# A change to a kernel

A Trainium2 kernel in raw Bass. Each change is traced through the code before it is run; then its result is given, and at the end why.

## The inputs

From the reference program:

~~~python
D_MODEL = 1024
BATCH = 1
SEQ = 256
DEPTH = 2
PLE_DIM = 256
Q_BLOCK = 128
RNN_WIDTH = 512
RNN_BLOCKS = 8
CONV_WIDTH = 4
LRU_C = 8.0
DSA_HEADS = 8
DSA_HEAD_DIM = 64
IDX_HEADS = 4
IDX_DIM = 64
DSA_TOPK_MAX = 256
MLA_HEADS = 16
MLA_Q_LORA = 512
MLA_KV_LORA = 256
MLA_NOPE = 64
MLA_ROPE = 32
MLA_V = 64
ROPE_BASE = 10000.0
D_FF = 4 * D_MODEL
DN_ALPHA = (2 * DEPTH) ** 0.25
DN_BETA = (8 * DEPTH) ** -0.25
LN_EPS = 1e-5
RMS_EPS = 1e-6
N_EVEN = (DEPTH + 1) // 2
N_ODD = DEPTH // 2
EVEN_SPLITS = (RNN_WIDTH, RNN_WIDTH, DSA_HEADS * DSA_HEAD_DIM, DSA_HEAD_DIM, DSA_HEAD_DIM,
               IDX_HEADS * IDX_DIM, IDX_DIM, IDX_HEADS)
EVEN_IN = sum(EVEN_SPLITS)
EVEN_MIX = RNN_WIDTH + DSA_HEADS * DSA_HEAD_DIM
MLA_DOWN = MLA_Q_LORA + MLA_KV_LORA + MLA_ROPE
MLA_MIX = MLA_HEADS * MLA_V
MIX_WIDTH = D_MODEL // 2
RET_HEAD_DIM = 128
RET_HEADS = MIX_WIDTH // RET_HEAD_DIM
RET_CHUNK = 128
RWKV_HEAD_DIM = 64
RWKV_HEADS = MIX_WIDTH // RWKV_HEAD_DIM
AAA_LORA = 64
def setup_inputs(seed=0):
    out = dict(first_inputs(seed))
    for name, value in second_inputs(seed + 1).items():
        if name != "x":
            out[name + "_2"] = value
    return out
def setup_inputs(seed=0):
    import zlib
    import numpy as np
    out = dict(_drawn_inputs(seed))
    spreads = {}
    factors = {'hy_conv_b': 5.038,
     'hy_ga_b': 8.0,
     'hy_gx_b': 8.0,
     'mla_q_norm': 8.0,
     'mla_kv_norm': 8.0,
     'norm1_g_2': 3.151,
     'norm2_g_2': 3.28,
     'final_norm_g_2': 8.563,
     'b_gate_2': 8.0,
     'ret_gn_g_2': 8.0,
     'rwkv_k_k_2': 32.28,
     'rwkv_k_a_2': 4.115,
     'rwkv_gn_g_2': 31.327,
     'b_router_group_2': 7.672,
     'b_router_expert_2': 14.646}
    for name, (base, spread) in spreads.items():
        noise = np.random.default_rng([zlib.crc32(name.encode()), seed]).standard_normal(out[name].shape)
        drawn = base * np.exp(spread * noise) if base else spread * noise
        out[name] = __import__('jax').numpy.asarray(drawn.astype(out[name].dtype))
    for name, factor in factors.items():
        out[name] = (out[name] * factor).astype(out[name].dtype)
    return out
~~~

## The kernel

This version passes the check below. Parts that the changes do not touch are left out, as marked.

~~~python
import math
from contextlib import ExitStack
import numpy as np
import concourse.bass as bass
from concourse import mybir
from concourse.alu_op_type import AluOpType as ALU
ACT = mybir.ActivationFunctionType
AX = mybir.AxisListType
F32 = mybir.dt.float32
I32 = mybir.dt.int32
P = 128
D = 1024
# ... lines 13 to 26 left out
N_EXP = N_GROUP * PER_GROUP
# ... lines 28 to 32 left out
GROUP = 4
N_ROUND = N_EXP // GROUP
GROUP_CHUNKS = 12
MOE_CHUNKS = N_ROUND * GROUP_CHUNKS
CHUNK_SLOTS = (1, 4, 5, 6, 7, 8, 3, 2, 0)
N_CHUNK_SLOTS = len(CHUNK_SLOTS)
WIDE_ROWS = (4, 4, 2)
SPREAD_CHUNK = 9
SLOTS = 4
# ... lines 42 to 63 left out
    put("dist", dist)
    freq = (np.float32(10000.0) ** (-np.arange(0, ROPE, 2, dtype=np.float32) / ROPE)).astype(np.float32)
    ang = (t.astype(np.float32)[None, :] * freq[:, None]).astype(np.float32)
    put("rope_cos", np.concatenate([np.cos(ang)] * 8))
    put("rope_sin", np.concatenate([-np.sin(ang), np.sin(ang)] * 4))
    put("causal", (dist >= 0).astype(np.float32))
    put("noncausal", np.where(dist >= 0, 0.0, -BIG))
    inv = (np.float32(10000.0) ** (-np.arange(64, dtype=np.float32) / np.float32(64))).astype(np.float32)
    put("inv_freq", np.concatenate([inv, inv])[:, None])
    put("sin_sign", np.where(p < 64, -1.0, 1.0)[:, None])
    lg = np.log1p(-np.exp2(-5.0 - np.arange(RET_H)))
    rel = p[None, :] - p[:, None]
    put("ret_decay_in", np.stack([np.where(rel >= 0, np.exp(g * np.maximum(rel, 0)), 0.0) for g in lg], 1)
        .reshape(P, -1) * P ** -0.5)
    put("ret_decay_k", np.stack([np.exp(g * (P - 1 - p)) for g in lg], 1) * P ** -0.5)
    put("ret_decay_q", np.stack([np.broadcast_to(np.exp(g * (p + 1.0))[None, :], (P, P)) for g in lg], 1)
        .reshape(P, -1))
    put("before", (p[:, None] < p[None, :]).astype(np.float32))
    put("upto", (p[:, None] <= p[None, :]).astype(np.float32))
    put("same16", (p[:, None] // 16 == p[None, :] // 16).astype(np.float32))
    put("eye16", (p[:, None] % 16 == np.arange(16)[None, :]).astype(np.float32))
    w = np.arange(32)
    put("low32", ((w[None, :] // 16 == (p[:, None] // 16) % 2) & (w[None, :] % 16 < p[:, None] % 16)).astype(np.float32))
    levels = []
    for b in (16, 32, 64):
        t_, s_ = p[:, None], p[None, :]
        levels.append(((s_ // (2 * b) == t_ // (2 * b)) & ((t_ // b) % 2 == 1) & ((s_ // b) % 2 == 0)))
    put("levels", np.concatenate(levels, 1).astype(np.float32))
    put("ramp", np.broadcast_to(np.arange(1, CAP + 1, dtype=np.float32), (P, CAP)))
    put("first4", np.broadcast_to(np.arange(4, 0, -1.0), (P, 4)))
    put("by8", (p[:, None] // 8 == np.arange(16)[None, :]).astype(np.float32))
    put("in8", (p[:, None] % 8 == np.arange(8)[None, :]).astype(np.float32))
    put("eps", np.full((P, 1), 1e-6))
    return np.ascontiguousarray(np.concatenate(cols, 1), dtype=np.float32), at
CONST, CONST_AT = constant_table()
TWO_PI = (6.28125, 0.0019350051879882812, 3.019915981956753e-07)
def h8(ap):
    return ap.rearrange("p (h d) -> p h d", h=8)
VECTORS = []
for _l in range(DEPTH):
    for _n in ("ln1_g", "ln1_b", "ln2_g", "ln2_b"):
        VECTORS.append((f"{_n}{_l}", KT, _n, _l))
VECTORS += [(f"conv_w{i}", 4, "hy_conv_w", (0, i)) for i in range(4)]
VECTORS += [("conv_b", 4, "hy_conv_b", 0), ("ga_b", 4, "hy_ga_b", 0), ("gx_b", 4, "hy_gx_b", 0),
            ("lam", 4, "hy_lambda", 0), ("q_norm", 4, "mla_q_norm", 0), ("kv_norm", 2, "mla_kv_norm", 0),
            ("c", KT, "c_2", 0), ("final_g", KT, "final_norm_g_2", None)]
for _l in range(DEPTH):
    VECTORS += [(f"norm1_g{_l}", KT, "norm1_g_2", _l), (f"norm2_g{_l}", KT, "norm2_g_2", _l),
                (f"b_ada{_l}", 48, "b_ada_2", _l), (f"b_gate{_l}", 24, "b_gate_2", _l),
                (f"ret_gn{_l}", 4, "ret_gn_g_2", _l), (f"mu{_l}", 14, "rwkv_mu_2", _l),
                (f"w0{_l}", 4, "rwkv_w0_2", _l), (f"a0{_l}", 4, "rwkv_a0_2", _l),
                (f"k_k{_l}", 4, "rwkv_k_k_2", _l), (f"k_a{_l}", 4, "rwkv_k_a_2", _l),
                (f"r_k{_l}", 4, "rwkv_r_k_2", _l), (f"rw_gn{_l}", 4, "rwkv_gn_g_2", _l)]
    VECTORS += [(f"cw{_l}{i}", 4, "conv_w_2", (_l, i)) for i in range(3)]
VEC_AT, _n = {}, 0
for _v in VECTORS:
    VEC_AT[_v[0]] = (_n, _v[1])
    _n += _v[1]
N_VEC = _n
STREAM = [("hy_in", (0, 1), 2), ("hy_out", (2, 3), 1)]
for _l in range(DEPTH):
    if _l == 1:
        STREAM += [("mla_down", (0, 1), 1), ("mla_uq", (2, 3), 1), ("mla_ukv", (0,), 1), ("mla_out", (2, 3), 1)]
# ... lines 127 to 132 stand in the diff
    for s in _slots:
        _uses[s] += _times
CHUNK_AT, _uses = {}, [0] * N_CHUNK_SLOTS
# ... lines 136 to 142 stand in the diff
for _l in range(DEPTH):
    if _l == 1:
        BANK_USES += [("mla_down", 4), ("mla_qr", 3), ("mla_rope", 3), ("mla_uq", 3), ("mla_k", 4), ("mla_v", 2),
                      ("mla", 8 * 2)]
    BANK_USES += [(f"p_in{_l}", 2), (("hy_out", "mla_out")[_l], 4), (f"ple_proj{_l}", 4), (f"mlp{_l}", 16),
                  (f"ple_gate{_l}", 4), (f"ada{_l}", 3), (f"ada_t{_l}", 3)]
for _l in range(DEPTH):
    BANK_USES += [(f"lora{_l}", 6), (f"kk_sum{_l}", 2), (f"rw_v{_l}", 2), (f"bonus{_l}", 2), (f"rw_bk{_l}", 2),
                  (f"mx{_l}", 8)]
    for _j in range(15):
        BANK_USES += [(f"step{_l}_{_j}", 1)]
        if 5 <= _j < 9:
            BANK_USES += [(f"rot{_l}_{_j - 5}", 1)]
        if _j == 10:
            BANK_USES += [(f"ret_v{_l}", 2)]
        if _j == 11:
            BANK_USES += [(f"ret_k{_l}", 1)]
        if _j == 12:
            BANK_USES += [(f"ret_s{_l}", 2)]
        if _j == 13:
            BANK_USES += [(f"ret_state{_l}", 1)]
    BANK_USES += [(f"turn{_l}", 4), (f"lev{_l}_0", 12), (f"lev{_l}_1", 12), (f"lev{_l}_2", 8), (f"ret_y{_l}", 2),
                  (f"nrr{_l}_0", 6), (f"ret_t{_l}", 2), (f"nrr{_l}_1", 6), (f"rec{_l}_0", 4), (f"rec{_l}_1", 3),
                  (f"rw_t{_l}", 1), (f"rconst{_l}", 1), (f"rw_u{_l}", 1),
                  (f"raw{_l}", 1), (f"sq_sum{_l}", 1), (f"logits{_l}", 1), (f"tok{_l}", 4)]
    BANK_USES += [(f"places{_l}", 1)]
BANK_USES += [("x_out", 4)]
BLOCK_ORDER = (7, 5, 4, 6, 0, 1, 2, 3, 8, 9, 10)
N_IN_PAIRS, N_GATE_PAIRS = 21, 12
CONV_PAIR, RET_PAIR, RW_PAIR, OUT_PAIR, OVER_PAIR, ROW_PAIR, PAIRS = 33, 37, 41, 45, 49, 50, 51
LAST_PAIR = [2 * q + 1 for q in range(10)] + [20] + [22 + 2 * q for q in range(6)] + [36, 40, 44, 46]
BANK_AT, _n = {}, 0
for _name, _k in BANK_USES:
    BANK_AT[_name] = _n
    _n += _k
SQUARES = (23, 29)
LAST_PAIRS = (2, 3, 0, 1)
def product_done(l, g, kind):
    return MOE_CHUNKS * l + GROUP_CHUNKS * g + 4 * (kind + 1)
class Count:
    def __init__(self):
        self.own, self.seen = 0, {}
    def up(self):
        self.own += 1
        return self.own
    def nxt(self, name, k=1):
        self.seen[name] = self.seen.get(name, 0) + k
        return self.seen[name]
def filled(n, i=0):
    return i + (n // BANKS + 1)
def emptied(n, i=0):
    return i + n // BANKS
def in_tiles(p):
    t = 4 * BLOCK_ORDER[p // 2] + 2 * (p % 2)
    return slice(t, t + 2)
def pair_after(l, p):
    n = PAIRS * l + p
    return n % BANKS, n // BANKS + 1
def loaded(u, i=0):
    return i * 16 + 16 * (u + 1)
KEYS = (slice(0, P), slice(P, P + S))
N_KEYS = P + S
def build(nc, a, out):
    with ExitStack() as ctx:
        def sb(name, shape, dt=F32):
            return ctx.enter_context(nc.sbuf_tensor(name, shape, dt))
# ... lines 209 to 249 left out
        names = [
# ... lines 251 to 260 left out
            "assigned", "over_found", "over_known", "sel_ready", "selw_ready", "xs_full", "xs_read_v", "xs_read_a", "swt_full", "swt_read",
            "chunk_used", "gu_read", "ht_full", "ht_read", "y_read_v", "y_read_a", "scattered",
            "x_new_layer", "out_stored", "vec_chain", "act_chain", "pool_chain"]
        sems = {n: ctx.enter_context(nc.semaphore(n)) for n in names}
# ... lines 265 to 268 left out
        slot_full = [ctx.enter_context(nc.semaphore(f"slot_full{s}")) for s in range(SLOTS)]
        chunk_full = [ctx.enter_context(nc.semaphore(f"chunk_full{s}")) for s in range(N_CHUNK_SLOTS)]
# ... lines 271 to 343 left out
        def _(sp):
# ... lines 345 to 347 left out
            def stream(name, srcs, per_bank, between=None):
                slots = SLOT_AT[name]
                times = [t for n_, _, t in STREAM if n_ == name][0]
                def body(i):
                    for j, (s, u) in enumerate(slots):
                        kind, k, stride = per_bank[j]
# ... lines 354 to 356 left out
                        else:
                            if kind == "bank":
# ... lines 359 to 362 left out
                        for dst, src in srcs(i, j):
                            sp.dma_start(dst, src).then_inc(slot_full[s], 16)
# ... lines 365 to 373 left out
                for j, (s, _) in enumerate(slots):
                    kind, k, stride = per_bank[j]
                    if kind == "bank":
# ... lines 377 to 384 left out
            def lin8(name, w):
                stream(name, lambda i, j: [(ring[SLOT_AT[name][j][0]][:].rearrange("p (k n) -> p k n", k=KT),
# ... lines 387 to 392 left out
            sp.dma_start(*hy_block(0, 1536, 1988)).then_inc(slot_full[0], 16)
            sp.dma_start(vec[:], a["vectors"]).then_inc(sems["inputs_loaded"], 16)
            sp.dma_start(const[:, P:], a["const"][:, P:]).then_inc(sems["inputs_loaded"], 16)
            sp.dma_start(*hy_block(1, 0, 512)).then_inc(slot_full[1], 16)
# ... lines 397 to 399 left out
            sp.dma_start(*hy_block(0, 512, 1024)).then_inc(slot_full[0], 16)
            n = BANK_AT["hy_xr"] + 1
            sp.wait_ge(bank_full[n % BANKS], filled(n))
            sp.dma_start(*hy_block(1, 1024, 1536)).then_inc(slot_full[1], 16)
# ... lines 404 to 406 left out
            def mlp(l):
                w1, w2 = a["mlp_w1"][l], a["mlp_w2"][l]
                nm = f"mlp{l}"
                def src(i, j):
                    c, is_down = j // 2, j % 2
                    s = SLOT_AT[nm][j][0]
# ... lines 413 to 446 left out
            stream("mla_uq", lambda i, j: [(ring[2 + j][:, 0:3072].rearrange("p (k n) -> p k n", k=4),
                                            uq[:, j * 768:(j + 1) * 768].rearrange("(k p) n -> p k n", p=P))],
                   [("bank", 0, 1), ("bank", 2, 1)])
            sp.wait_ge(*released[0])
            sp.dma_start(ring[0][:].rearrange("p (k n) -> p k n", k=2),
                         a["mla_w_ukv"][0].rearrange("(k p) n -> p k n", p=P)).then_inc(slot_full[0], 16)
            released[0] = (sems["part_full"], 4)
            lin8("mla_out", a["mla_w_out"][0])
            load_p(1)
            ple_proj(1)
            mlp(1)
            sp.wait_ge(bank_full[(BANK_AT["ple_proj1"] + 3) % BANKS], filled(BANK_AT["ple_proj1"] + 3))
            sp.dma_start(posi, a["positions_2"].to_broadcast([P, S])).then_inc(sems["pos_loaded"], 16)
            for l in range(DEPTH):
                def weights(q):
                    s = 3 if q in (17, 19) or (q % 2 and q < 17) else 2
                    if q < 2:
                        sp.wait_ge(*released[s])
                    else:
                        b, full = pair_after(l, LAST_PAIR[q - 2])
                        sp.wait_ge(dense_full[b], full)
                    if q < 10:
                        c = 512 * BLOCK_ORDER[q]
                        src, dst = a["w_in_2"][l][:, c:c + 512], ring[s][:, :].rearrange("p (k n) -> p k n", k=KT)
                    elif q == 10:
                        src, dst = a["w_in_2"][l][:, 5120:5376], ring[s][:, 0:2048].rearrange("p (k n) -> p k n", k=KT)
                    elif q < 17:
                        c = 512 * (q - 11)
                        src, dst = a["w_gate_2"][l][:, c:c + 512], ring[s][:, :].rearrange("p (k n) -> p k n", k=KT)
                    elif q < 20:
                        src, dst = a["w_branch_2"][l, (2, 0, 1)[q - 17]], ring[s][:, :].rearrange("p (k n) -> p k n", k=4)
                    else:
                        src, dst = a["w_o_2"][l][:, 0:512], ring[s][:, :].rearrange("p (k n) -> p k n", k=KT)
                    sp.dma_start(dst, src.rearrange("(k p) n -> p k n", p=P)).then_inc(slot_full[s], 16)
                weights(0)
                weights(1)
                last_small = BANK_AT["rg_gates"] + 3 if l == 0 else BANK_AT["raw0"]
                sp.wait_ge(bank_full[last_small % BANKS], filled(last_small))
                sp.dma_start(small_w[0:64, 0:512], a["rwkv_w_lora_2"][l]).then_inc(sems["small_loaded"], 16)
                sp.dma_start(small_w[64:128, 0:512], a["rwkv_a_lora_2"][l]).then_inc(sems["small_loaded"], 16)
                sp.dma_start(small_w[:, 512:1024], a["rwkv_g_lora_2"][l]).then_inc(sems["small_loaded"], 16)
                for q in range(2, 5):
                    weights(q)
                sp.wait_ge(bank_full[(BANK_AT[f"lora{l}"] + 5) % BANKS], filled(BANK_AT[f"lora{l}"] + 5))
                sp.dma_start(small_w[:, 0:288].rearrange("p (k n) -> p k n", k=KT)[:, :, 0:4],
                             a["w_router_group_2"][l].rearrange("(k p) n -> p k n", p=P)).then_inc(sems["small_loaded"], 16)
                sp.dma_start(small_w[:, 0:288].rearrange("p (k n) -> p k n", k=KT)[:, :, 4:36],
                             a["w_router_expert_2"][l].rearrange("(k p) n -> p k n", p=P)).then_inc(sems["small_loaded"], 16)
                sp.dma_start(small_w[0:1, 288:292], a["b_router_group_2"][l:l + 1]).then_inc(sems["small_loaded"], 16)
                sp.dma_start(small_w[0:1, 292:324], a["b_router_expert_2"][l:l + 1]).then_inc(sems["small_loaded"], 16)
                for q in range(5, 21):
                    weights(q)
                sp.wait_ge(sems["branch_done"], l + 1)
                sp.dma_start(ring[0][:, :].rearrange("p (k n) -> p k n", k=KT),
                             a["w_o_2"][l][:, 512:1024].rearrange("(k p) n -> p k n", p=P)).then_inc(slot_full[0], 16)
                wg, wu, wdn = a["w_exp_gate_2"][l], a["w_exp_up_2"][l], a["w_exp_down_2"][l]
                def load_chunk(c):
                    g, j = divmod(c, GROUP_CHUNKS)
                    kind, j = divmod(j, 4)
                    w = (wg, wu, wdn)[kind][GROUP * g:GROUP * (g + 1)].rearrange("e (p k) n -> p e k n", p=P)
                    s, _ = CHUNK_AT[l, c]
                    if kind == 2 and g == N_ROUND - 1:
                        w = wdn[N_EXP - GROUP:].rearrange("e (k p) n -> p e k n", p=P)
# ... lines 510 to 522 stand in the diff
                    t, h = divmod(j, 2)
                    k = WIDE_ROWS[kind]
                    if c == SPREAD_CHUNK:
                        sp.dma_start(chunk_slot[s].rearrange("p (e k n) -> p e k n", e=2, k=k)[:, 1, 1, :],
                                     w[:, 3, 1, :]).then_inc(chunk_full[s], 16)
                        return
                    sp.dma_start(chunk_slot[s].rearrange("p (e k n) -> p e k n", e=2, k=k),
                                 w[:, 2 * h:2 * (h + 1), k * t:k * (t + 1), :]).then_inc(chunk_full[s], 16)
                c0 = MOE_CHUNKS * l
                slot_free = {}
                slot_free[1] = slot_free[4] = slot_free[5] = (sems["branch_done"], l + 1)
                slot_free[6] = slot_free[7] = slot_free[8] = (sems["merged"], l + 1)
                for s, p_ in ((3, RW_PAIR + 3), (2, OUT_PAIR + 1), (0, OUT_PAIR + 3)):
                    b, full = pair_after(l, p_)
                    slot_free[s] = (dense_full[b], full)
                for c in range(MOE_CHUNKS - GROUP_CHUNKS):
                    if c < N_CHUNK_SLOTS:
                        sp.wait_ge(*slot_free[CHUNK_AT[l, c][0]])
                    else:
                        sp.wait_ge(sems["chunk_used"], c0 + c - N_CHUNK_SLOTS + 1)
                    load_chunk(c)
                    if c == SPREAD_CHUNK - 1:
                        sp.wait_ge(sems["assigned"], l + 1)
                        s, _ = CHUNK_AT[l, c]
                        w = wdn[2:4].rearrange("e (p k) n -> p e k n", p=P)
                        for (e, kk), place in SPREAD.items():
                            sp.dma_start(place, w[:, e - 2, kk, :]).then_inc(chunk_full[s], 16)
                sp.wait_ge(sems["over_known"], L.nxt("over_known"))
                with nc.sync.If(nc.sync.value_load(flag[0:1, 0:1], min_val=0, max_val=2 * S) > 0):
                    sp.wait_ge(sems["chunk_used"], MOE_CHUNKS * (l + 1) - GROUP_CHUNKS)
                    F_ = spill[l]
                    def spill_block(j, e):
                        w = (wg, wu, wdn)[j][bass.ds(e, 1)]
                        sp.dma_start(ring[1 + j][:].rearrange("p (k n) -> p k n", k=(KT, KT, 4)[j]),
                                     w.rearrange("o (k p) n -> p (o k) n" if j == 2 else "o (p k) n -> p (o k) n", p=P)).then_inc(
                            F_[f"spill_slot{j}"], 16)
                    for j in range(3):
                        spill_block(j, 0)
                    with nc.sync.Fori(1, N_EXP) as e:
                        sp.wait_ge(F_["spill_full"], e * 4)
                        spill_block(0, e)
                        spill_block(1, e)
                        sp.wait_ge(F_["spill_down"], e)
                        spill_block(2, e)
                    sp.wait_ge(F_["spill_down"], N_EXP)
                for c in range(MOE_CHUNKS - GROUP_CHUNKS, MOE_CHUNKS):
                    sp.wait_ge(sems["chunk_used"], c0 + c - N_CHUNK_SLOTS + 1)
                    load_chunk(c)
                for c in range(MOE_CHUNKS - N_CHUNK_SLOTS, MOE_CHUNKS):
                    s, _ = CHUNK_AT[l, c]
                    if s < SLOTS:
                        released[s] = (sems["chunk_used"], c0 + c + 1)
            for b in range(4):
                sp.wait_ge(bank_read[b], filled(out_use(b)))
                sp.dma_start(out[0, (b % 2) * P:(b % 2 + 1) * P, OUT_COLS[b // 2]], out_rows(b)).then_inc(sems["out_stored"], 16)
            sp.wait_ge(sems["out_stored"], 64)
        @block.tensor
        def _(pe):
            L = Count()
            mm = nc.tensor.matmul
            used = [0]
            def mul(o, lhsT, rhs, first=True, last=True, **kw):
                return mm(o, lhsT=lhsT, rhs=rhs, start=first, stop=last, **kw)
# ... lines 586 to 599 left out
            def lin8(name, rhs, w=S, ready=None):
                n0, slots = BANK_AT[name], SLOT_AT[name]
                times = [t for n_, _, t in STREAM if n_ == name][0]
                def body(i):
                    for b, (s, u) in enumerate(slots):
                        pe.wait_ge(slot_full[s], loaded(u, i))
# ... lines 606 to 648 left out
            def down(W, src, last_too, fresh=False):
                for kk in range(4):
                    if kk % last_too == 0:
                        yield kk
                    for m in range(KT):
                        ins = mul(acc[m // 2][:, (m % 2) * S:(m % 2 + 1) * S], W[:, kk, m * P:(m + 1) * P],
                                  src(kk), fresh and kk == 0 and m % 2 == 0, False, skip_group_check=True)
# ... lines 656 to 672 left out
            pe.wait_ge(slot_full[0], loaded(0))
# ... lines 674 to 703 left out
            pe.wait_ge(slot_full[1], loaded(0))
            for j in range(2):
                hy_pair(BANK_AT["hy_xr"] + j, slot(1, KT), 2 * j)
            pe.wait_ge(slot_full[0], loaded(1))
# ... lines 708 to 721 left out
            pe.wait_ge(slot_full[1], loaded(1))
# ... lines 723 to 773 left out
            def hy_out_half(j, o, tiles, fresh):
                s, u = SLOT_AT["hy_out"][j // 2]
                pe.wait_ge(slot_full[s], loaded(u))
# ... lines 777 to 808 left out
            def ffn_and_ple(l, mixer):
                last = BANK_AT[mixer] + 3
                norm_of_sum((bank_read[last % BANKS], filled(last)))
                s, u = SLOT_AT[f"ple_proj{l}"][0]
                pe.wait_ge(slot_full[s], loaded(u))
# ... lines 814 to 821 left out
                n0, slots = BANK_AT[nm], SLOT_AT[nm]
                base = L.seen.get("ff_act", 0)
                ready = normed(KT)
                def hidden(i):
                    for c in range(2):
                        s, u = slots[2 * c]
                        pe.wait_ge(slot_full[s], loaded(u, i))
# ... lines 829 to 834 left out
                        pe.wait_ge(slot_full[s], loaded(u, i))
                        for kk in down(slot(s, 4), lambda kk: FF[:, 4 * c + kk, :], 2, isinstance(i, int) and c == 0):
                            pe.wait_ge(sems["ff_act"], i * 4 + (base + 2 * c + kk // 2 + 1))
# ... lines 838 to 867 left out
            (s0, u0), (s1, u1) = SLOT_AT["mla_down"]
            pe.wait_ge(slot_full[s0], loaded(u0))
# ... lines 870 to 874 left out
            pe.wait_ge(slot_full[s1], loaded(u1))
# ... lines 876 to 893 left out
            def q_columns(head, c0, c1):
                b, h = divmod(head, 8)
                return lambda k: slot(SLOT_AT["mla_uq"][b][0], 4, 768)[:, k, 96 * h + c0:96 * h + c1]
# ... lines 897 to 902 left out
            for b, (s, u) in enumerate(SLOT_AT["mla_uq"]):
                pe.wait_ge(slot_full[s], loaded(u))
# ... lines 905 to 918 left out
            s, u = SLOT_AT["mla_ukv"][0]
            pe.wait_ge(slot_full[s], loaded(u))
# ... lines 921 to 961 left out
            for l in range(DEPTH):
# ... lines 963 to 970 left out
                def dense_half(i):
# ... lines 972 to 974 left out
                    even, odd = SLOT_AT[f"mid_even{l}"][0][1], SLOT_AT[f"mid_odd{l}"][0][1]
# ... lines 976 to 999 left out
                    if h == 0:
                        if first:
                            if s == 0:
                                u = SLOT_AT[f"w_o_tail{l}"][0][1]
# ... lines 1004 to 1007 left out
                            pe.wait_ge(slot_full[s], loaded(u))
# ... lines 1009 to 1290 left out
                r0 = N_ROUND * l
                def first_gather(p):
                    for h in range(2):
                        k = 2 * p + h
                        for tt in range(TT):
                            ins = mul(bank[2 + p % 2][:, h * P:(h + 1) * P], HTOK[:, tt * D + k * P:tt * D + (k + 1) * P], sel(SEL, 0, tt),
                                      tt == 0, tt == TT - 1)
                    ins.then_inc(sems["xs_full"], 1)
                def gather(g):
                    pe.wait_ge(sems["sel_ready"], r0 + g + 1)
                    for k in range(KT):
                        for tt in range(TT):
                            ins = mul(bank[2 + k // 4][:, (k % 4) * P:(k % 4 + 1) * P],
                                      HTOK[:, tt * D + k * P:tt * D + (k + 1) * P], sel(SEL, g, tt), tt == 0, tt == TT - 1)
                        if k % 4 == 3:
                            ins.then_inc(sems["xs_full"], 1)
                def chunk(g, kind, j):
                    s, full = CHUNK_AT[l, GROUP_CHUNKS * g + 4 * kind + j]
                    pe.wait_ge(chunk_full[s], full)
                    return chunk_slot[s].rearrange("p (e k n) -> p e k n", e=2, k=WIDE_ROWS[kind])
                def rows(e):
                    return slice(e * CAP, (e + 1) * CAP)
                def first_gate_product(j):
                    s, full = CHUNK_AT[l, j]
                    pe.wait_ge(chunk_full[s], full)
                    W = chunk_slot[s].rearrange("p (e k n) -> p e k n", e=GROUP, k=2)
                    for kk in range(2):
                        k = 2 * j + kk
                        for e in range(GROUP):
                            ins = mul(bank[0][rows(e), :], XS[:, k * P + e * CAP:k * P + (e + 1) * CAP], W[:, e, kk, :],
                                      k == 0, k == KT - 1)
                    ins.then_inc(sems["chunk_used"], 1)
                def gate_or_up(g, kind, t):
                    W = [chunk(g, kind, 2 * t), chunk(g, kind, 2 * t + 1)]
                    for kk in range(4):
                        k = 4 * t + kk
                        for e in range(GROUP):
                            ins = mul(bank[kind][rows(e), :], XS[:, k * P + e * CAP:k * P + (e + 1) * CAP], W[e // 2][:, e % 2, kk, :],
                                      k == 0, k == KT - 1)
                    ins.then_inc(sems["chunk_used"], 2)
                def down_product(g, t):
                    W = [chunk(g, 2, 2 * t), chunk(g, 2, 2 * t + 1)]
                    spread = GROUP_CHUNKS * g + 8 + 2 * t + 1 == SPREAD_CHUNK
                    for kk in range(2):
                        k = 2 * t + kk
                        for b in range(2):
                            for e in range(GROUP):
                                ins = mul(bank[2 + b][rows(e), :], HE[:, k * P + e * CAP:k * P + (e + 1) * CAP],
                                          (SPREAD[e, kk] if spread and (e, kk) in SPREAD else W[e // 2][:, e % 2, kk, :])[:, b * 512:(b + 1) * 512],
                                          k == 0, k == 3)
                    ins.then_inc(sems["chunk_used"], 2)
                def whole(g, kind, e):
                    s, full = CHUNK_AT[l, GROUP_CHUNKS * g + 4 * kind + e]
                    pe.wait_ge(chunk_full[s], full)
                    return chunk_slot[s].rearrange("p (k n) -> p k n", k=2 * WIDE_ROWS[kind])
                def whole_gate_or_up(g, kind):
                    for e0 in (0, 2):
                        W = [whole(g, kind, e) for e in (e0, e0 + 1)]
                        for k in range(KT):
                            for e in (e0, e0 + 1):
                                ins = mul(bank[kind][rows(e), :], XS[:, k * P + e * CAP:k * P + (e + 1) * CAP], W[e - e0][:, k, :],
                                          k == 0, k == KT - 1)
                        ins.then_inc(sems["chunk_used"], 2)
                def whole_down(g):
                    for e0 in (0, 2):
                        W = [whole(g, 2, e) for e in (e0, e0 + 1)]
                        for k in range(4):
                            for b in range(2):
                                for e in (e0, e0 + 1):
                                    ins = mul(bank[2 + b][rows(e), :], HE[:, k * P + e * CAP:k * P + (e + 1) * CAP],
                                              W[e - e0][:, k, b * 512:(b + 1) * 512], k == 0, k == 3)
                        ins.then_inc(sems["chunk_used"], 2)
                def last_down(j):
# ... lines 1364 to 1377 stand in the diff
                    pe.wait_ge(sems["y_read_a"], (N_ROUND + 3) * l + N_ROUND + j)
                    for m in (2 * q, 2 * q + 1):
                        ins = mul(acc[q][:, (m % 2) * S:(m % 2 + 1) * S], YE[:, m * P:(m + 1) * P], SWT, False, False,
                                  skip_group_check=True)
                    ins.then_inc(sems["scattered"], 1)
                def scatter(g):
                    pe.wait_ge(sems["swt_read"], r0 + g + 1)
                    pe.wait_ge(sems["y_read_v"], (N_ROUND - 1) * l + g + 1)
                    pe.wait_ge(sems["y_read_a"], (N_ROUND + 3) * l + g + 1)
                    for m in range(KT):
                        ins = mul(acc[m // 2][:, (m % 2) * S:(m % 2 + 1) * S], YE[:, m * P:(m + 1) * P], SWT,
                                  g == 0 and m % 2 == 0, False, skip_group_check=True)
                def gate(g):
                    x = (N_ROUND + 1) * l + g + 2
                    scatter(g - 1)
                    pe.wait_ge(sems["xs_read_v"], x)
                    pe.wait_ge(sems["xs_read_a"], x)
                    whole_gate_or_up(g, 0)
                def first_gate():
# ... lines 1397 to 1408 stand in the diff
                    first_gather(3)
                    pe.wait_ge(sems["xs_read_v"], x + 2)
                    first_gate_product(2)
                    pe.wait_ge(sems["router_w"], L.nxt("router_w"))
                    b, full = pair_after(l, ROW_PAIR)
                    for tt in range(TT):
                        ins = nc.tensor.transpose(acc[b][0:N_EXP, tt * P:(tt + 1) * P], sm[:, W3 + tt * 32:W3 + (tt + 1) * 32], C("ident"))
                    ins.then_inc(dense_full[b], 1)
                    pe.wait_ge(sems["xs_read_a"], x + 2)
                    first_gate_product(3)
                def spill_products():
                    pe.wait_ge(sems["over_known"], L.nxt("over_known"))
                    with nc.tensor.If(nc.tensor.value_load(flag[0:1, 0:1], min_val=0, max_val=2 * S) > 0):
                        F_ = spill[l]
                        pe.wait_ge(sems["swt_read"], r0 + N_ROUND - 1)
                        pe.wait_ge(sems["y_read_v"], (N_ROUND - 1) * (l + 1))
                        pe.wait_ge(sems["y_read_a"], (N_ROUND + 3) * l + N_ROUND - 1)
                        for f in range(4):
                            for h in range(2):
                                for tt in range(TT):
                                    ins = nc.tensor.transpose(bank[f][:, h * S + tt * P:h * S + (tt + 1) * P],
                                                              HTOK[:, tt * D + (2 * f + h) * P:tt * D + (2 * f + h + 1) * P], C("ident"))
                            ins.then_inc(F_["spill_turned"], 1)
                        pe.wait_ge(F_["spill_x"], 4)
                        def spill_expert(e):
                            for j in range(2):
                                pe.wait_ge(F_[f"spill_slot{j}"], e * 16 + 16)
                            Wg, Wu = slot(1, KT), slot(2, KT)
                            for f in range(4):
                                if not isinstance(e, int):
                                    pe.wait_ge(F_["spill_read"], e * 4 + (f - 3))
                                for h in range(2):
                                    for k in range(KT):
                                        ins = mul(bank[f][:, h * S:(h + 1) * S], (Wg, Wu)[h][:, k, f * P:(f + 1) * P], HSP[:, k, :],
                                                  k == 0, k == KT - 1)
                                ins.then_inc(F_["spill_full"], 1)
                            pe.wait_ge(F_["spill_slot2"], e * 16 + 16)
                            W = slot(3, 4)
                            for kk in range(4):
                                pe.wait_ge(F_["spill_h"], e * 4 + (kk + 1))
                                for m in range(KT):
                                    ins = mul(acc[m // 2][:, (m % 2) * S:(m % 2 + 1) * S], W[:, kk, m * P:(m + 1) * P], FF[:, kk, :],
                                              False, False, skip_group_check=True)
                            ins.then_inc(F_["spill_down"], 1)
                        spill_expert(0)
                        with nc.tensor.Fori(1, N_EXP) as e:
                            spill_expert(e)
                n_places = BANK_AT[f"places{l}"]
                pe.wait_ge(bank_read[n_places % BANKS], filled(n_places))
                for g in range(N_ROUND):
                    if g == N_ROUND - 1:
                        spill_products()
                    if g == 1:
                        for p in (OVER_PAIR, ROW_PAIR):
                            b, full = pair_after(l, p)
                            pe.wait_ge(dense_read[b], full)
                    if g:
# ... lines 1466 to 1472 stand in the diff
                            gate_or_up(g, 1, t)
                    if g + 1 < N_ROUND:
                        gather(g + 1)
                    pe.wait_ge(sems["gu_read"], r0 + g + 1)
                    for kk in range(4):
                        ins = nc.tensor.transpose(bank[0][:, kk * P:(kk + 1) * P], SG.rearrange("p (q k) -> p k q", k=4)[:, kk, :] if g < N_ROUND - 1
                                                  else SG[:, kk * P:(kk + 1) * P], C("ident"))
                    ins.then_inc(sems["ht_full"], 1)
                    pe.wait_ge(sems["selw_ready"], r0 + g + 1)
                    for tt in range(TT):
                        ins = nc.tensor.transpose(bank[1][:, tt * P:(tt + 1) * P], sel(SELW, g, tt), C("ident"))
                    ins.then_inc(sems["swt_full"], 1)
                    pe.wait_ge(sems["ht_read"], r0 + g + 1)
                    if g + 1 < N_ROUND:
                        pe.wait_ge(sems["xs_read_v"], (N_ROUND + 1) * l + g + 3)
                        pe.wait_ge(sems["xs_read_a"], (N_ROUND + 1) * l + g + 3)
                    if 0 < g < N_ROUND - 1:
                        whole_down(g)
                    elif g == 0:
                        for t in range(2):
                            down_product(g, t)
                pe.wait_ge(sems["swt_read"], r0 + N_ROUND)
                for j in (0, 2):
                    last_down(j)
                    if l and j:
                        for m in range(BANK_AT["x_out"], BANK_AT["x_out"] + 4):
                            pe.wait_ge(bank_read[m % BANKS], emptied(m))
                        turn_out(0)
                        turn_out(1)
                    else:
                        idle_products(bank[0], 4)
                    last_down(j + 1)
                    last_scatter(j)
                    last_scatter(j + 1)
            def sums_by_token(t, first, last):
                for k in (2 * t, 2 * t + 1):
                    for tt in range(TT):
                        ins = mul(acc[3][:, tt:tt + 1], SQ[:, k, tt * P:(tt + 1) * P], C("ones")[:, 0:1],
                                  first and k == 2 * t and tt == 0, last and k == 2 * t + 1, skip_group_check=True)
                return ins
            pe.wait_ge(sems["presummed"], L.nxt("presummed"))
            sums_by_token(0, True, False)
            turn_out(2)
            pe.wait_ge(sems["norm_sq"], L.nxt("norm_sq"))
            sums_by_token(2, False, False)
            pe.wait_ge(sems["norm_sq"], L.nxt("norm_sq"))
            sums_by_token(3, False, True).then_inc(sems["norm_sum"], 1)
            turn_out(3)
        CMID, CEND, CEXP, OMKA = 84, 92, 96, 100
        HS, HV = 104, 112
        RL, RT, R8 = 124, 200, 250
        C36, GPERM, SPERM, RSTD, TOP8, REP8 = 32, 68, 76, 198, 226, 104
        def layer_vec(name, k):
            return V_(name)[:, k:k + 1]
        @block.vector
        def _(dve):
            L = Count()
            v = nc.vector
            def copy_out(n, dst, src=None):
                dve.wait_ge(bank_full[n % BANKS], filled(n))
                v.tensor_copy(dst, bk(n)[:, :] if src is None else src).then_inc(bank_read[n % BANKS], 1)
            def inverse():
                dve.wait_ge(sems["norm_std"], L.nxt("norm_std"))
# ... lines 1536 to 1826 left out
            for l in range(DEPTH):
# ... lines 1828 to 2157 left out
                def choose(g):
# ... lines 2159 to 2164 left out
                    dve.wait_ge(sems["sel_ready"], N_ROUND * l + g + 1)
# ... lines 2166 to 2178 left out
                r0, xs0, xr0 = N_ROUND * l, (2 * N_ROUND + 4) * l, (N_ROUND + 1) * l
                def rows_out(b, k0, k1):
# ... lines 2181 to 2183 left out
                    ins.then_inc(sems["xs_read_v"], 1)
                def gathered(g):
                    dve.wait_ge(sems["xs_full"], xs0 + 2 * g + 3)
                    rows_out(2, 0, 4)
                dve.wait_ge(sems["xs_full"], xs0 + 1)
# ... lines 2189 to 2203 left out
                dve.wait_ge(sems["xs_full"], xs0 + 3)
# ... lines 2205 to 2227 left out
                for g in range(N_ROUND):
                    if g == N_ROUND - 1:
# ... lines 2230 to 2236 left out
                    if g + 1 < N_ROUND:
# ... lines 2238 to 2240 left out
                    if g + 2 < N_ROUND:
                        choose(g + 2)
                        weigh(g + 2)
                    if g < N_ROUND - 1:
# ... lines 2245 to 2264 left out
        def _(act):
# ... lines 2266 to 2441 left out
            for l in range(DEPTH):
# ... lines 2443 to 2578 left out
                r0 = N_ROUND * l
                xs0 = (2 * N_ROUND + 4) * l
# ... lines 2581 to 2585 left out
                def gathered(g):
                    act.wait_ge(sems["xs_full"], xs0 + 2 * g + 4)
                    rows_out(4, 8)
                act.wait_ge(sems["xs_full"], xs0 + 2)
                rows_out(2, 4)
                act.wait_ge(sems["xs_full"], xs0 + 4)
# ... lines 2592 to 2607 left out
                for g in range(N_ROUND):
                    if g == N_ROUND - 1:
# ... lines 2610 to 2614 left out
                    if g + 1 < N_ROUND:
# ... lines 2616 to 2618 left out
                    if g < N_ROUND - 1:
                        act.wait_ge(sems["chunk_used"], product_done(l, g, 2))
                        f(YE[:, 512:1024], bank[3][:, :], ACT.Copy).then_inc(sems["y_read_a"], 1)
                for j, q in enumerate(LAST_PAIRS):
                    if j % 2 == 0:
                        act.wait_ge(sems["xs_full"], xs0 + 2 * N_ROUND + 3 + j // 2)
                    else:
                        act.wait_ge(sems["chunk_used"], MOE_CHUNKS * (l + 1) - 3 + j)
# ... lines 2627 to 2635 left out
        def _(pool):
# ... lines 2637 to 2716 left out
            for l in range(DEPTH):
# ... lines 2718 to 2728 left out
                with nc.gpsimd.If(nc.gpsimd.value_load(flag[0:1, 0:1], min_val=0, max_val=2 * S) > 0):
                    nc.gpsimd.dma_start(cw_dram[l], pT[0:N_EXP, 0, :]).then_inc(spill[l]["spill_stored"], 16)
                    pool.wait_ge(spill[l]["spill_stored"], 16)
                    pool.wait_ge(sems["chunk_used"], MOE_CHUNKS * (l + 1) - GROUP_CHUNKS)
# ... lines 2733 to 2756 left out
def program(nc, shapes):
    a = {n: nc.dram_tensor(f"in_{n}", s, mybir.dt.from_np(d), kind="ExternalInput").ap() for n, (s, d) in shapes.items()}
    out = nc.dram_tensor("out_0", (1, S, D), F32, kind="ExternalOutput").ap()
# ... lines 2760 to 2768 left out
~~~

## The check

Each version is built for the chip and then run in the instruction-level simulator with its race detector on. The run must end, and the outputs must be finite and agree with the reference within bounds. A version can fail by a data race, a semaphore race, a deadlock, NaN or inf, wrong values, a read of memory that it has not written, or a refusal by the build. The simulator fills memory that was never written with NaN and refuses most reads of bytes that still belong to an earlier tile.

## Change 1, to the kernel above

~~~diff
--- before.py
+++ after.py
@@ -127,6 +127,7 @@
     STREAM += [(f"ple_proj{_l}", (1,), 1), (f"mlp{_l}", (0, 1, 2, 3), 4), (f"ple_gate{_l}", (0, 1), 1)]
 for _l in range(DEPTH):
     STREAM += [(f"mid_even{_l}", (2,), 11), (f"mid_odd{_l}", (3,), 10), (f"w_o_tail{_l}", (0,), 1)]
+    STREAM += [(f"down_rest{_l}", (0, 1, 2, 3), 1)]
 SLOT_AT, _uses = {}, [0] * SLOTS
 for _name, _slots, _times in STREAM:
     SLOT_AT[_name] = [(s, _uses[s]) for s in _slots]
@@ -136,7 +137,7 @@
 for _l in range(DEPTH):
     for _c in range(MOE_CHUNKS):
         _s = CHUNK_SLOTS[_c % N_CHUNK_SLOTS]
-        _uses[_s] += 1 + (_c >= MOE_CHUNKS - 4) + 3 * (_c == SPREAD_CHUNK - 1)
+        _uses[_s] += 1 + 3 * (_c == SPREAD_CHUNK - 1)
         CHUNK_AT[_l, _c] = (_s, 16 * _uses[_s])
 BANK_USES = [("x_in", 4), ("hy_kv", 2), ("dsa_v", 1), ("idx", 4), ("hy_xr", 2), ("hy_yr0", 1), ("rg_gates", 4),
              ("hy_yr1", 1), ("hy_q", 2), ("dsa", 4 * 2)]
@@ -510,13 +511,13 @@
                         h, k = 1 - j // 2, 2 * (j % 2)
                         for kk in range(2):
                             sp.dma_start(chunk_slot[s].rearrange("p (e k n) -> p e k n", e=GROUP, k=2)[:, :, kk, :],
-                                         w[:, :, k + kk, h * 512:(h + 1) * 512]).then_inc(chunk_full[s], 16)
+                                         w[:, :, k + kk, h * 512:(h + 1) * 512]).then_inc(slot_full[j] if kk else chunk_full[s], 16)
                         return
                     if kind == 0 and g == 0:
                         sp.dma_start(chunk_slot[s].rearrange("p (e k n) -> p e k n", e=GROUP, k=2),
                                      w[:, :, 2 * j:2 * (j + 1), :]).then_inc(chunk_full[s], 16)
                         return
-                    if g:
+                    if 0 < g < N_ROUND - 1 or g and kind == 0:
                         sp.dma_start(chunk_slot[s].rearrange("p (k n) -> p k n", k=2 * WIDE_ROWS[kind]), w[:, j, :, :]).then_inc(
                             chunk_full[s], 16)
                         return
@@ -1364,14 +1365,17 @@
                     s, full = CHUNK_AT[l, MOE_CHUNKS - 4 + j]
                     pe.wait_ge(chunk_full[s], full)
                     W = chunk_slot[s].rearrange("p (e k n) -> p e k n", e=GROUP, k=2)
-                    for c in range(2):
-                        for kk in range(2):
+                    for kk in range(2):
+                        if kk:
+                            rest, u = SLOT_AT[f"down_rest{l}"][j]
+                            pe.wait_ge(slot_full[rest], loaded(u))
+                        for c in range(2):
                             k = 2 * (j % 2) + kk
                             for e in range(GROUP):
                                 ins = mul(bank[2 + c][rows(e), 0:S], HE[:, k * P + e * CAP:k * P + (e + 1) * CAP],
                                           W[:, e, kk, c * S:(c + 1) * S], k == 0, k == 3)
-                        if c == 0 and j % 2:
-                            ins.then_inc(sems["xs_full"], 1)
+                            if c == 0 and k == 3:
+                                ins.then_inc(sems["xs_full"], 1)
                     ins.then_inc(sems["chunk_used"], 1)
                 def last_scatter(j):
                     q = LAST_PAIRS[j]
@@ -1397,12 +1401,12 @@
                     x = (N_ROUND + 1) * l
                     pe.wait_ge(sems["sel_ready"], r0 + 1)
                     first_gather(0)
-                    first_gather(1)
-                    pe.wait_ge(sems["xs_read_v"], x + 1)
-                    first_gate_product(0)
                     b, full = pair_after(l, OVER_PAIR)
                     pe.wait_ge(sems["over_found"], L.nxt("over_found"))
                     mul(acc[b][:, 0:64], C("ones"), sm[:, W3:W3 + 64]).then_inc(dense_full[b], 1)
+                    pe.wait_ge(sems["xs_read_v"], x + 1)
+                    first_gate_product(0)
+                    first_gather(1)
                     first_gather(2)
                     pe.wait_ge(sems["xs_read_a"], x + 1)
                     first_gate_product(1)
@@ -1466,7 +1470,7 @@
                         gate(g)
                     else:
                         first_gate()
-                    if g:
+                    if 0 < g < N_ROUND - 1:
                         whole_gate_or_up(g, 1)
                     else:
                         for t in range(2):
~~~

### Trace

1. Hunks in order.
 - STREAM gains `down_rest{l}`, slots 0 to 3, one use per layer. It shifts the `slot_full` targets of later layers.
 - `CHUNK_AT` drops the extra use for the last four chunks. It lowers `chunk_full` targets.
 - `load_chunk`: the second of two DMAs for a last-four chunk now increments `slot_full[j]`. The whole-expert path now excludes kind 1 of the last round.
 - `last_down`: kk becomes the outer loop, with a wait on `slot_full[rest]` before kk = 1. The `xs_full` increment moves to `c == 0 and k == 3`.
 - `first_gate`: the `over_found` product moves before product 0, and `first_gather(1)` moves after it.
 - Tensor engine round loop: the last round uses `gate_or_up(g, 1, t)`.

2. Sizes. The router columns 4:36 give N_EXP = 32, so N_ROUND = 8 and MOE_CHUNKS = 96. The last round holds chunks 84 to 95: gate 84-87, up 88-91, down 92-95. By `CHUNK_SLOTS[c % 9]`, chunks 87, 88, 89, 90 sit in slots 3, 2, 0, 1, chunk 91 in slot 4, and 92 to 95 in 5, 6, 7, 8.

3. Do the stream counts match the new DMAs? Slot 2 before the middle stage: hy_out 1, mlp0 4, mla_uq 1, mla_out 1, mlp1 4, so 11. `mid_even0` adds 11, giving 22. `down_rest0` on slot 2 has u = 22, so its target is `loaded(22)` = 368, and `mid_even1` starts at u = 23, target 384. Slot 3: 11 + 10 = 21, so `down_rest0` waits for 352 and `mid_odd1` starts at 368. `load_chunk` passes j in 0..3 from `divmod(j, 4)`, and `SLOT_AT[f"down_rest{l}"][j]` is (j, u). The totals agree. `chunk_full` for 92 to 95 receives one 16 each, which matches the reduced use. The arithmetic closes.

4. Does the last round's up layout agree on both sides? For g = 7, kind 1, the load falls to `t, h = divmod(j, 2)` with k = 4 and stores `w[:, 2*h:2*(h+1), 4*t:4*(t+1), :]`. `gate_or_up` reads chunks 2t and 2t+1 as `W[e // 2][:, e % 2, kk, :]` at k = 4t + kk. j = 0 holds experts 0-1, rows 0-3; j = 3 holds experts 2-3, rows 4-7. The row order `(p k)` is the same in both paths, and `SPREAD_CHUNK` = 9 cannot match 88-91. Counting stays at +2 per pair: 90, then 92. Consistent.

5. Does the reordered `last_down` still accumulate properly? For j = 0: kk = 0 writes k = 0 to banks 2 and 3 with start, then kk = 1 writes k = 1. For j = 1: k = 2, 3. The four experts use rows e*CAP, CAP = 32 (128 rows over GROUP = 4), one quadrant each, so a start flag clears only its own quadrant and bank. The `xs_full` increment falls on the last c = 0 product at k = 3, which occurs only for odd j and after all bank 2 products. Closed.

6. Does `first_gate` still protect its banks? `first_gather(0)` writes bank 2, `first_gather(1)` bank 3, `first_gather(2)` bank 2 again. The `xs_read_v` wait for x + 1 still precedes gather 2. `xs_full` increments still come in order, 1 then 2. The `over_found` wait now comes after one gather; the lines that produce `over_found` are left out. Vector's printed wait `xs0 + 1` is satisfied by gather 0 already issued, so no printed line makes a cycle.

7. Who else increments `slot_full[2]` and `slot_full[3]` near the down loads? At the end of layer 0, sync sets `released[s] = (sems["chunk_used"], c0 + c + 1)` for ring slots. With c0 = 0 this gives `released[3]` = 88 and `released[2]` = 89. Layer 1 begins with `weights(0)`, s = 2, and `weights(1)`, s = 3; for q < 2 the only wait is `sp.wait_ge(*released[s])`. Each then issues a DMA with `.then_inc(slot_full[s], 16)`.

8. Is the rest DMA of chunk 94 finished by then? Chunk 94 is issued after `chunk_used` ≥ 94 - 9 + 1 = 86; chunk 95 after 87, which is met at 88 when the last gate ends. Sync then waits for 89, met at 90 when up t = 0 ends. Nothing there waits for `slot_full[2]` = 368. Tensor's wait for 368 stands in `last_down(2)`, after up t = 1, the transposes, `last_down(0)`, `last_down(1)` and two scatters. So `weights(0)` of layer 1 can be issued with chunk 94's second half still in flight, both adding to `slot_full[2]`.

9. Could queue order save it? Both DMAs are issued by sync. The Trainium skill's page on DMA says completion is not FIFO per issuing engine, and that two DMAs in flight sharing one semaphore let a wait pass before the earlier one has fully landed, since the later one's engine completions fill the count. From 352, the wait for 368 can be met by a mixture of `down_rest0` and `weights(0)` increments. Then `last_down(2)` would read `W[:, e, 1, ...]` of slot 7 partly unloaded.

10. Slot 3 repeats it. `weights(1)` waits for 88, already passed by 90, while chunk 95's rest DMA adds to `slot_full[3]`, target 352; the same mixture can meet it. Before the change both DMAs of a chunk added to that chunk's own `chunk_full`, and tensor waited for their sum, so the next layer's weights had no part in the count. Slots 0 and 1 are safe across the transition: slot 0's next use, `w_o_tail1`, comes after `branch_done` of layer 1, and slot 1 gets no middle-stage load.

11. Forecast. Layouts, counts and banks agree. The unordered pair of increments on `slot_full[2]` and `slot_full[3]` at the layer boundary is present on every schedule as a missing order; actual stale data behind it is only possible. The detector should meet the semaphore race first.

Verdict before the run: it fails with a semaphore race (chance of passing: 8 in 100).

### Result

The version failed with a semaphore race.

~~~text
SemaphoreRace: PE (I-5770) waits for semaphore $219 slot_full2 >= 368, which can be met by SP (I-576) (incremented it to 368) and also by SP (I-581) (incremented it to 384): on hardware the wait may pass after either.
~~~

## Trying a fix

Step 9 found this: 368 is `down_rest0`'s target in `last_down(2)`, and 384 comes from layer 1's `weights(0)`; step 10 covers `slot_full[3]`. A repair must order those loads after the counted increments; a wait in `weights` covers both slots and keeps the `chunk_used` wait.

~~~diff
--- before.py
+++ after.py
@@ -464,4 +464,7 @@
                     if q < 2:
                         sp.wait_ge(*released[s])
+                        if l:
+                            rest, u = SLOT_AT[f"down_rest{l - 1}"][s]
+                            sp.wait_ge(slot_full[rest], loaded(u))
                     else:
                         b, full = pair_after(l, LAST_PAIR[q - 2])
~~~

Sync now waits for 368 on slot 2 and 352 on slot 3 before it adds layer 1's increments, so each comes after the increments that tensor's wait counts. Both DMAs are already issued by then and wait for nothing later, so no cycle arises. No count changes, and `released` still guards the ring bytes. A second fault hidden in layer 1 or in the left-out lines remains the main risk. Chance of passing: 88 in 100.

The patched version passed the check.

The check finds no race with the waits for 368 and 352 in `weights`; it was not run on a chip, and the slot 3 wait was not tested alone. It cures the fault: each of layer 1's first two loads waits until the down half on its own semaphore has landed, and what sync issues later waits behind them. "A repair must order those loads after the counted increments" is too narrow: ordering them after tensor's waits would also do.

## Why change 1 failed

For a wait for at least a count of DMA increments, an uncounted increment is safe only if it is ordered after the wait or after the increments that it counts. The message applies that rule, and the Trainium skill's DMA page gives the hardware reason. A chip could be harmed, since tensor could read the second half (kk = 1) of chunk slot 7 before it has landed.

The trace in hindsight. Steps 3 and 7 to 9 decided it, and they hold. Step 10's second case, slot 3 with target 352 and `weights(1)`, is real by the code but not named by the message; the patched version orders it in the same way. Step 6 rested on left-out `over_found` lines; the patched version keeps that reordering and the check accepts it, as it does the up layout of step 4 and the loop order of step 5.

To carry over. When a DMA's completion is moved onto a semaphore that another stream also uses, find that stream's next increment and check that it is ordered after the consumer's wait, or after the increments which that wait counts. Matching totals do not show this.
